# A change to a kernel

A Trainium2 kernel in Tile. Each change is traced through the code before it is run; then its result is given, and at the end why.

## The inputs

From the reference program:

~~~python
D_MODEL = 2048
BATCH = 1
SEQ = 256
DEPTH = 1
D_A = D_MODEL // 2
HEAD_SIZE = 64
N_HEADS_A = D_A // HEAD_SIZE
LORA_W = 64
LORA_A = 64
D_B = D_MODEL // 2
CONV_GROUPS = 16
CONV_WIDTH = 3
N_BRANCH = 2
RMS_EPS = 1e-6
GN_EPS = 64e-5
COLS_A = 3 * D_A + LORA_W + LORA_A
OFF_ZA = COLS_A
OFF_B = OFF_ZA + D_A
OFF_GATE = OFF_B + 4 * D_B
N_IN = OFF_GATE + N_BRANCH * D_MODEL
D_MIX = D_MODEL
D_HYENA = D_MIX // 2
D_ATTN = D_MIX - D_HYENA
N_DIFF_HEADS = 8
DIFF_HEAD_DIM = D_ATTN // (2 * N_DIFF_HEADS)
VAL_DIM = 2 * DIFF_HEAD_DIM
D_QK = 2 * N_DIFF_HEADS * DIFF_HEAD_DIM
D_IN = 3 * D_HYENA + 2 * D_QK + N_DIFF_HEADS * VAL_DIM
ROT_DIM = DIFF_HEAD_DIM // 4
ROPE_THETA = 500000.0
Q_BLOCK = 128
HYENA_ORDER = 2
SHORT_CONV = 3
FILTER_EMB = 33
FILTER_HIDDEN = 64
N_DIRS = 2
DECAY_TARGET = 1e-2
FAST_DECAY_PCT = 0.3
SLOW_DECAY_PCT = 1.5
MIN_DECAY = math.log(DECAY_TARGET) / SLOW_DECAY_PCT
MAX_DECAY = math.log(DECAY_TARGET) / FAST_DECAY_PCT
D_FF = 5632
LN_EPS = 1e-5
def setup_inputs(seed=0):
    out = dict(first_inputs(seed))
    for name, value in second_inputs(seed + 1).items():
        if name != "x":
            out[name + "_2"] = value
    return out
def setup_inputs(seed=0):
    import zlib
    import numpy as np
    out = dict(_drawn_inputs(seed))
    spreads = {}
    factors = {'ada_b': 3.705,
     'post_gain': 3.101,
     'w2': 3.316,
     'k_k': 8.0,
     'k_a': 3.841,
     'lnx_gain': 5.289,
     'lnx_bias': 8.0,
     'hyena_norm_g_2': 3.64,
     'lambda_q1_2': 4.078,
     'lambda_k1_2': 8.0,
     'lambda_k2_2': 8.0,
     'subln_g_2': 4.487,
     'ln2_b_2': 2.816,
     'ln3_b_2': 2.87}
    for name, (base, spread) in spreads.items():
        noise = np.random.default_rng([zlib.crc32(name.encode()), seed]).standard_normal(out[name].shape)
        drawn = base * np.exp(spread * noise) if base else spread * noise
        out[name] = __import__('jax').numpy.asarray(drawn.astype(out[name].dtype))
    for name, factor in factors.items():
        out[name] = (out[name] * factor).astype(out[name].dtype)
    return out
~~~

## The kernel

This version passes the check below. Parts that the changes do not touch are left out, as marked.

~~~python
import math
from contextlib import ExitStack
import numpy as np
import concourse.bass as bass
import concourse.tile as tile
from concourse import mybir
from concourse._compat import with_exitstack
F32 = mybir.dt.float32
F32R = mybir.dt.float32r
I32 = mybir.dt.int32
AF = mybir.ActivationFunctionType
ALU = mybir.AluOpType
AX = mybir.AxisListType
PSUM = bass.MemoryType.PSUM
DRAM = bass.MemoryType.DRAM
P = 128
D = 2048
T = 256
DA = 1024
DFF = 5632
NSLOT = 17
ALPHA = 2.0 ** 0.25
LAM_INIT = 0.8 - 0.6 * math.exp(0.0)
# ... lines 24 to 33 stand in the diff
    out = {}
    out["c_ident"] = np.eye(P, dtype=f)
    i = np.arange(P)
    q = np.arange(32)
    m = np.concatenate([q[:, None] < q[None, :], q[:, None] <= q[None, :]], axis=1)
    out["c_mask"] = np.tile(m, (4, 1)).astype(f)
    out["c_bd"] = ((i[:, None] // 64) == (i[None, :] // 64)).astype(f)
    sel = (i % 32 == 0).astype(f)
    out["c_sel"] = np.ascontiguousarray(sel[:, None])
    inv = 500000.0 ** (-np.arange(0, 16, 2) / 16.0)
    ang = np.arange(T)[:, None] * inv[None, :]
    cs = np.stack([np.cos(ang), np.sin(ang)], axis=1)
    out["c_rope"] = np.ascontiguousarray(
        cs.reshape(2, P, 2, 8).transpose(1, 0, 2, 3)
    ).astype(f)
# ... lines 49 to 55 left out
    deltas = np.abs(np.linspace(math.log(1e-2) / 1.5, math.log(1e-2) / 0.3, 1024))
# ... lines 57 to 67 left out
def block_kernel(ctx: ExitStack, tc: tile.TileContext, a: dict, y_out: bass.AP, dbg=None):
# ... lines 69 to 71 left out
    wp = ctx.enter_context(tc.tile_pool(name="wp", bufs=1))
    sp = ctx.enter_context(tc.tile_pool(name="sp", bufs=NSLOT))
    tp2 = ctx.enter_context(tc.tile_pool(name="tp2", bufs=1))
    mmp = ctx.enter_context(tc.tile_pool(name="mmp", bufs=4, space=PSUM))
    tpp = ctx.enter_context(tc.tile_pool(name="tpp", bufs=2, space=PSUM))
    dram = ctx.enter_context(tc.tile_pool(name="dram", bufs=1, space=DRAM))
    def dump(name, t):
        if dbg is not None and name in dbg:
            g_.dma_start(out=dbg[name], in_=t)
    def slot(shape, name, dt=F32):
        return sp.tile(shape, dt, tag="s", name=name)
    def big(name):
        return tp2.tile([P, 512], F32, tag="t2", bufs=3, name=name)
    def sml(name, n=256):
        return tp2.tile([P, n], F32, tag="t1", bufs=7, name=name)
    def evt(name, n=256):
        return tp2.tile([P, n], F32, tag="ev", bufs=4, name=name)
    def tiny(name, n=16):
        return tp2.tile([P, n], F32, tag="t0", bufs=8, name=name)
    turn = [0]
    def ps_tile(shape, name, tag=None):
        if tag is None:
            turn[0] ^= 1
            tag = turn[0]
        return tpp.tile(shape, F32, tag=("tp", "tq")[tag], name=name)
    def mm_tile(shape, name):
        return mmp.tile(shape, F32, tag="mm", name=name)
    def tt(out, x, y, op):
        return v_.tensor_tensor(out, x, y, op)
    def ts(out, x, s1, op0, s2=None, op1=None):
        if s2 is None:
            return v_.tensor_scalar(out, x, s1, None, op0)
        return v_.tensor_scalar(out, x, s1, s2, op0, op1)
    def stt(out, x, s, op0, y, op1):
        return v_.scalar_tensor_tensor(out, x, s, y, op0, op1)
    def act(out, x, f, **kw):
        return s_.activation(out, x, f, **kw)
    def split(x, hi, lo):
        act(hi, x, AF.Copy)
        tt(lo, x, hi.bitcast(F32), ALU.subtract)
    def cload(name, shape, src=None, eng=None):
# ... lines 113 to 135 stand in the diff
    sel = cload("c_sel", [P, 1])
    def packed(name, vecs, eng):
        rows = sum(ap.shape[0] for _, ap in vecs)
        assert rows <= P
        pk = sml(name, P)
        r = 0
        where = {}
        for key, ap in vecs:
            n = ap.shape[0]
            eng.dma_start(out=pk[r:r + n, :], in_=ap)
            where[key] = (r, n)
            r += n
        ps = ps_tile([P, P], name + "ps")
        te.transpose(ps[:, :rows], pk[:rows, :], ident[:rows, :rows])
# ... lines 150 to 172 left out
    def units(W, K, n0, nw):
        kr = 2048 // nw
        kh = kr // 2
        for k0 in range(0, K, kr):
            raw = wp.tile([P, 2048], F32, tag="raw", bufs=3, name="raw")
            rv = raw.rearrange("p (k n) -> p k n", n=nw)
            nc.sync.dma_start(
                out=rv,
                in_=W[k0 * P:(k0 + kr) * P, n0:n0 + nw].rearrange("(k p) n -> p k n", p=P),
            )
            for h in range(2):
                hi = wp.tile([P, 1024], F32R, tag="hi", bufs=3, name="hi")
                lo = wp.tile([P, 1024], F32R, tag="lo", bufs=3, name="lo")
                split(raw[:, h * 1024:(h + 1) * 1024], hi, lo)
                yield (
                    k0 + h * kh, kh,
                    hi.rearrange("p (k n) -> p k n", n=nw),
                    lo.rearrange("p (k n) -> p k n", n=nw),
                )
    def mm3(pt, x, hi, lo, t, kt, K):
        xh = x[:, 0, t * P:(t + 1) * P]
        xl = x[:, 1, t * P:(t + 1) * P]
# ... lines 195 to 201 stand in the diff
        while k < K:
            wide = first or (last and k + 6 >= K)
            n = min(6 if wide else 2, K - k)
            grp = [next(us) for _ in range(n // 2)]
            for seq in ([[0], [1]] if wide else [[0, 1]]):
                for k0, kh, hi, lo in grp:
                    for j in range(kh):
                        kt = k0 + j
                        x = xT(kt)
                        for t in seq:
                            mm3(pts[t], x, hi[:, j, :], lo[:, j, :], t, kt, K)
# ... lines 213 to 219 stand in the diff
            if kb and mid is not None:
                mid()
            for n in ns:
                for k0, kh, hi, lo in units(W[kb * P:ke * P], ke - kb, n * 512, 512):
                    for j in range(kh):
                        kt = kb + k0 + j
                        x = xT(kt)
                        for t in range(2):
# ... lines 228 to 234 stand in the diff
            for j in range(kh):
                kt = k0 + j
                x = xT(kt)
                te.matmul(pt, lhsT=hi[:, j, f * P:(f + 1) * P], rhs=x, start=kt == 0, stop=False)
                te.matmul(pt[:, 0, :], lhsT=lo[:, j, f * P:(f + 1) * P], rhs=x[:, 0, :],
# ... lines 240 to 254 stand in the diff
        return lambda kt: tiles[kt // 4][:, kt % 4]
    def put_T(src, dst, t):
        ps = ps_tile([P, 4, P], "putT")
        for i in range(4):
            te.transpose(ps[:, i, :], src[:, i * P:(i + 1) * P], ident)
        split(ps, dst[:, :, 0, t * P:(t + 1) * P], dst[:, :, 1, t * P:(t + 1) * P])
    def rsqrt(r, v, t):
        ts(r.bitcast(I32), v.bitcast(I32), 1, ALU.logical_shift_right)
        ts(r.bitcast(I32), r.bitcast(I32), -1, ALU.mult, 0x5F3759DF, ALU.add)
        for _ in range(3):
            tt(t, r, r, ALU.mult)
            stt(t, t, -0.5, ALU.mult, v, ALU.mult)
            stt(r, t, 1.5, ALU.add, r, ALU.mult)
    def rstd_of(out, ssum, scale, eps_):
# ... lines 269 to 273 left out
        ts(vt[:, :n], ssum, scale, ALU.mult, eps_, ALU.add)
# ... lines 275 to 285 left out
    def x_side():
# ... lines 287 to 290 left out
        for t in range(2):
# ... lines 292 to 295 left out
            for i in range(4):
                xs = big("xs")
                ts(xs, xn[t][:, i * 512:(i + 1) * 512], rs[:, t:t + 1], ALU.mult)
                ps = ps_tile([P, 4, P], "xT", 0)
# ... lines 300 to 305 left out
    def filter_side():
# ... lines 307 to 353 left out
        for o in range(2):
            oh = slice(o * 64, (o + 1) * 64)
            for ch in range(2):
                c5 = slice(ch * 512, (ch + 1) * 512)
# ... lines 358 to 360 left out
                for e in range(2):
                    for d in range(2):
# ... lines 363 to 365 left out
                        tt(ft[:, e, d, :], ps, dec[:, e, c5], ALU.mult)
                        if d == 1 and e == 0:
                            v_.memset(ft[0:1, e, 1, :], 0.0)
                        yield 0.6
                    tt(su[e], ft[:, e, 0, :], ft[:, e, 1, :], ALU.add)
                    tt(ft[:, e, 0, :], ft[:, e, 0, :], ft[:, e, 1, :], ALU.subtract)
                    yield 1.2
                for r in range(2):
                    ps = [ps_tile([P, 512], f"fk{e}", 0) for e in range(2)]
                    for e in range(2):
                        te.matmul(ps[e], lhsT=fwd_[:, e, r, :], rhs=ft[:, e, 0, :] if r else su[e],
                                  start=True, stop=True)
                    od = ft[:, r, 1, :]
                    act(od, ps[1], AF.Copy)
                    tt(K4[:, r, :], ps[0], od, ALU.add)
# ... lines 381 to 387 stand in the diff
            raw = wp.tile([P, 2048], F32, tag="raw", bufs=3, name="raw")
            rv = raw.rearrange("p (k n) -> p k n", n=512)
            nc.sync.dma_start(
                out=rv,
                in_=a["ada_w"][0, u * 512:(u + 1) * 512, n0:n0 + 512].rearrange("(k p) n -> p k n", p=P),
            )
            for g in range(4):
                te.matmul(pa[32 * g:32 * g + 32, :], lhsT=crep[:, u * 4 + g, :], rhs=rv[:, g, :],
                          start=u == 0, stop=u == 3)
            tick(ADA_SPARE)
        row = big("adarow")
        act(row, pa, AF.Copy)
        ps = ps_tile([P, 4], "adac", 1)
        for i in range(4):
            te.matmul(ps[:, i:i + 1], lhsT=row[:, i * P:(i + 1) * P], rhs=sel[:, 0:1], start=True, stop=True)
        return ps
    w_in = a["w_in"][0]
    def mixed(out, ps, m):
        s = evt("mixs")
        halves(s, ps)
        q = evt("mixq", 258)
# ... lines 409 to 414 stand in the diff
        return of(hT), w_in, 16, n0 + c * 512, 512, lambda f, ps: done(c * 4 + f, ps)
    pts0 = [mm_tile([P, 2, T], "pt") for _ in range(4)]
    us0 = units(w_in, 16, 0, 512)
    held = []
    def r0_products():
        while held:
            t_unit(pts0, of(hT), held.pop(0), 16, lambda f, ps: mixed(rm[:, f, :], ps, f))
    Gc = const.tile([P, 16], F32, name="Gc")
    Sc = const.tile([P, 16], F32, name="Sc")
    for n in range(4):
        c4 = slice(n * 4, n * 4 + 4)
        ps = ada_col(D + n * 512)
        tt(Gc[:, c4], ps, ad1[:, c4], ALU.add)
        tt(Gc[:, c4], Gc[:, c4], col["pre_gain"][:, c4], ALU.mult)
        r0_products()
# ... lines 430 to 436 stand in the diff
            ts(x, x, Gc[:, k:k + 1], ALU.mult, Sc[:, k:k + 1], ALU.add)
            split(x, hT[n][:, k % 4, 0, :], hT[n][:, k % 4, 1, :])
    for i in range(4):
        dump(f"hT{i}", hT[i].bitcast(F32))
    r0_products()
    def spectra_side():
        for (o, ch), K4 in K4s.items():
            nc.sync.dma_start(out=Kf[o, ch], in_=K4)
            yield 1.5
    col.update(packed("pk2", [
        ("conv_w", a["conv_w"][0].rearrange("w (r p) -> (w r) p", p=P)),
        ("hcw", a["hyena_conv_w_2"][0].rearrange("w (r p) -> (w r) p", p=P)),
        ("hcb", rows_of(a["hyena_conv_b_2"][0])),
    ], g_))
# ... lines 451 to 469 left out
    t_chunk(of(hT), w_in, 16, 3072, 128, lambda f, ps: mixed(xwa, ps, 24))
    def decay_side():
        dc.update({z: slot([P, 8, T], z) for z in ("Pd", "Pi", "Aa")})
        Pd, Pi, Aa = dc["Pd"], dc["Pi"], dc["Aa"]
        act(xwa[0:64, :], xwa[0:64, :], AF.Tanh)
        W = [slot([P, 8, T], f"W{i}") for i in range(2)]
        for j in range(8):
            js = slice(j * P, (j + 1) * P)
            pl = ps_tile([P, T], "pl", 0)
            te.matmul(pl, lhsT=lora[0:64, js], rhs=xwa[0:64, :], start=True, stop=True)
            act(W[0][:, j, :], pl, AF.Sigmoid, bias=col["w0"][:, j:j + 1])
            pA = ps_tile([P, T], "pA", 1)
            te.matmul(pA, lhsT=lora[64:128, js], rhs=xwa[64:128, :], start=True, stop=True)
            act(Aa[:, j, :], pA, AF.Sigmoid, bias=col["a0"][:, j:j + 1])
            yield 0.4
        e4 = 0.25 * math.exp(-0.5)
        st = slot([P, 8, T], "scan1")
        g_.memset(st, 0.0)
        for h in range(2):
            hs = slice(4 * h, 4 * h + 4)
            act(W[1][:, hs, :], W[0][:, hs, :], AF.Exp, scale=e4)
            act(W[0][:, hs, :], W[0][:, hs, :], AF.Exp, scale=-e4)
            for w, dst in ((W[0], Pd), (W[1], Pi)):
                wh = w[:, hs, :]
                act(wh, wh, AF.Square)
                act(wh, wh, AF.Square)
                w0_ = wh.rearrange("p j (c t) -> p (j c) t", t=32)[:, :, 0]
                s0_ = st[:, hs, :].rearrange("p j (c t) -> p (j c) t", t=32)[:, :, 0]
                v_.tensor_copy(s0_, w0_)
                v_.memset(w0_, 0.0)
                fl = [z.rearrange("p j t -> p (j t)") for z in (dst[:, hs, :], wh, st[:, hs, :])]
                v_.tensor_tensor_scan(fl[0], fl[1], fl[2], 0.0, ALU.mult, ALU.add)
                yield 1.4
            for j in range(4 * h, 4 * h + 4):
                z = sml("pinv")
                tt(z, Pd[:, j, :], Pi[:, j, :], ALU.mult)
                ts(z, z, -1.0, ALU.mult, 2.0, ALU.add)
                tt(Pi[:, j, :], Pi[:, j, :], z, ALU.mult)
                yield 0.9
            v_.tensor_copy(PC[:, hs, :], Pd[:, hs, :].rearrange("p j (c t) -> p j c t", t=32)[:, :, :, 31])
        dump("Pd", Pd)
        dump("Aa", Aa)
# ... lines 512 to 524 left out
    def k_side(hf):
# ... lines 526 to 530 left out
        AR.append(ar)
        pk = ps_tile([P, 4, 2, 2], "pnorm", 0)
        for g in range(4):
            j = 4 * hf + g
            sq = sml("ksq")
            act(sq, km[:, j, :], AF.Square, scale=col["k_k"][:, j:j + 1])
# ... lines 537 to 543 left out
        for g in range(4):
# ... lines 545 to 563 left out
            act(ka, Aa[:, j, :], AF.Identity, scale=col["k_a"][:, j:j + 1], bias=oka[:, j:j + 1])
# ... lines 565 to 567 left out
    def r_side(hf):
        for g in range(4):
            j = 4 * hf + g
            r = rm[:, j, :]
            tt(AR[hf][:, g, 1, :], r, dc["Pd"][:, j, :], ALU.mult)
            tt(r, r, km[:, j, :], ALU.mult)
            bdr = sml("bdr", 128)
            act(bdr, bd, AF.Copy, scale=col["r_k"][:, j:j + 1])
            pb = ps_tile([P, T], "pbon", 0)
            te.matmul(pb, lhsT=bdr, rhs=r, start=True, stop=True)
            act(r, pb, AF.Copy)
            yield 0.7
    def lr_side(hf):
        if not LR:
            LR["b"] = slot([P, 32, 64], "LRb")
            LR["k"] = slot([P, 32, 64], "LRk")
        for z in "bk":
            for m in range(2):
                ps = ps_tile([P, 8, 64], "plr", m)
                r = slice(64 * m, 64 * m + 64)
                for c in range(8):
                    for g in range(4):
                        te.matmul(
                            ps[32 * g:32 * g + 32, c, :].rearrange("p (a t) -> p a t", a=2),
                            lhsT=lt[z][r, 4 * hf + g, c * 32:c * 32 + 32],
                            rhs=AR[hf][r, g, :, c * 32:c * 32 + 32],
                            start=True, stop=True,
                        )
                o0 = hf * 16 + m * 8
                tt(LR[z][:, o0:o0 + 8, :], ps, mask.unsqueeze(1).to_broadcast([P, 8, 64]), ALU.mult)
                yield 0.7
    N = {}
    def nat_side(z, src):
        N[z] = slot([P, 8, 4, 64], "N" + z)
        for hf in range(2):
            yield from nat_half(src, N[z], hf)
    def bonus_side():
        for j in range(8):
            tt(rm[:, j, :], rm[:, j, :], vT[:, j, :], ALU.mult)
            yield 0.4
    sol = {}
    def solve_side():
        LX = slot([P, 2, 32, 32], "LX")
        Lp, X = LX[:, 0], LX[:, 1]
        TX = slot([P, 2, 1024], "TX")
        sol["S"] = TX[:, 0, :].rearrange("p (i j v) -> p i j v", i=2, j=8)
        sol["XT"] = XT = TX[:, 1, :].rearrange("p (c t) -> p c t", t=32)
        v_.transpose(Lp, LR["b"][:, :, 0:32].rearrange("p c t -> p t c"))
        g_.memset(X, 0.0)
        g_.memset(X.rearrange("p a b -> p (a b)")[:, 0:1024:33], 1.0)
        yield 1.2
        for t in range(1, 32):
            tm = TX[:, 0, 0:t * t].rearrange("p (j i) -> p j i", i=t)
            tt(tm, X[:, 0:t, 0:t].rearrange("p i j -> p j i"),
               Lp[:, t, 0:t].unsqueeze(1).to_broadcast([P, t, t]), ALU.mult)
            v_.tensor_reduce(X[:, t, 0:t], tm, AX.X, ALU.add)
            yield 0.2 + 0.0021 * t * t
        v_.transpose(XT.rearrange("p c t -> p t c"), X)
        yield 1.2
# ... lines 627 to 631 left out
    def by_m():
        hs = list(heads())
        return [hs[i * 4:i * 4 + 4] for i in range(4)]
    def chain_side():
        sol["Y"] = Y = slot([P, 8, 4, 64], "Y")
        Bn, Kn, Vn, XT = N["b"], N["k"], N["v"], sol["XT"]
        S = None
        for c in range(8):
            cs = slice(c * 32, c * 32 + 32)
            def cm(m):
                return (m // 2) * 16 + (m % 2) * 8 + c
            pz = [ps_tile([P, 2, 64], f"pz{i}", i) for i in range(2)]
            for hs in by_m():
                for m, g, hf, r, j, q in hs:
                    te.matmul(pz[m % 2][q, hf, :], lhsT=LR["k"][q, cm(m), 0:32], rhs=Vn[q, c, m, :],
                              start=True, stop=c == 0)
                if c:
                    for m, g, hf, r, j, q in hs:
                        te.matmul(pz[m % 2][q, hf, :], lhsT=AR[hf][r, g, 0, cs], rhs=S[r, j, :],
                                  start=False, stop=True)
# ... lines 652 to 664 stand in the diff
                for m, g, hf, r, j, q in heads():
                    te.matmul(pst[g][r, hf, :], lhsT=Kn[q, c, m, :], rhs=Vn[q, c, m, :], start=True, stop=False)
                    te.matmul(pst[g][r, hf, :], lhsT=Bn[q, c, m, :], rhs=U[q, m, :], start=False, stop=True)
                Sn = sol["S"][:, c % 2]
                pcb = PC[:, :, c].rearrange("p (h g) -> p h g", g=4)
                for g in range(4):
                    sg_ = Sn.rearrange("p (h g) v -> p h g v", g=4)[:, :, g, :]
                    if c:
                        so = S.rearrange("p (h g) v -> p h g v", g=4)[:, :, g, :]
                        tt(sg_, so, pst[g], ALU.add)
# ... lines 675 to 681 stand in the diff
                    te.matmul(py[m % 2][q, hf, :], lhsT=LR["k"][q, cm(m), 32:64], rhs=Vn[q, c, m, :],
                              start=True, stop=False)
                for m, g, hf, r, j, q in hs:
                    te.matmul(py[m % 2][q, hf, :], lhsT=LR["b"][q, cm(m), 32:64], rhs=U[q, m, :],
                              start=False, stop=c == 0)
                if c:
                    for m, g, hf, r, j, q in hs:
                        te.matmul(py[m % 2][q, hf, :], lhsT=AR[hf][r, g, 1, cs], rhs=S[r, j, :],
                                  start=False, stop=True)
# ... lines 691 to 698 stand in the diff
        Yv = Y.rearrange("p c m v -> p (c m) v")
        mu = tp2.tile([P, 32], F32, tag="gn", bufs=2, name="gmu")
        var = tp2.tile([P, 32], F32, tag="gn", bufs=2, name="gvar")
        ysq = slot([P, 32, 64], "ysq")
        for q in range(2):
            h = slice(16 * q, 16 * q + 16)
            v_.tensor_reduce(mu[:, h], Yv[:, h, :], AX.X, ALU.add)
            ts(mu[:, h], mu[:, h], 1.0 / 64, ALU.mult)
            yield 1.2
            tt(Yv[:, h, :], Yv[:, h, :], mu[:, h].unsqueeze(2).to_broadcast([P, 16, 64]), ALU.subtract)
            act(ysq[:, h, :], Yv[:, h, :], AF.Square)
            yield 1.1
            v_.tensor_reduce(var[:, h], ysq[:, h, :], AX.X, ALU.add)
            rstd_of(var[:, h], var[:, h], 1.0 / 64, GN_EPS)
# ... lines 713 to 715 left out
        for hf in range(2):
            ya = slot([P, 4, 2, T], f"yaT{hf}", F32R)
            yaT.append(ya)
            pss = []
            for cb in range(2):
# ... lines 721 to 724 left out
                pss.append(ps)
# ... lines 726 to 738 left out
    ybT = []
    def yb_side():
        for i in range(2):
            yb = slot([P, 4, 2, T], f"ybT{i}", F32R)
            ybT.append(yb)
            for g in range(4):
                split(bg[:, 4 * i + g, :], yb[:, g, 0, :], yb[:, g, 1, :])
                yield 0.4
        for i in range(2):
            dump(f"ybT{i}", ybT[i].bitcast(F32))
    gpl = []
    def gate_side():
        gp = slot([P, D], "gp")
        gpl.append(gp)
        def load(n, u):
            raw = wp.tile([P, 2048], F32, tag="raw", bufs=3, name="raw")
            rv = raw.rearrange("p (k n) -> p k n", n=512)
            n0 = 2 * D + n * 512
            nc.sync.dma_start(
                out=rv, in_=a["ada_w"][0, u * 512:(u + 1) * 512, n0:n0 + 512].rearrange("(k p) n -> p k n", p=P))
            return rv
        for n in range(4):
# ... lines 761 to 774 stand in the diff
            g_.dma_start(out=pg, in_=a["post_gain"][0, c5].partition_broadcast(P))
            ps = ps_tile([P, 512], "pgate")
            te.matmul(ps, lhsT=ones, rhs=gp[:, c5], start=True, stop=True)
# ... lines 778 to 803 stand in the diff
        s = evt("hbs")
        halves(s, ps)
        tt(u[:, 2:258], s, cg[:, j, :], ALU.mult)
        y = evt("cy")
        act(y, u[:, 2:258], AF.Copy, scale=col["conv_w"][:, 16 + j:17 + j])
# ... lines 809 to 821 stand in the diff
        for n in range(4):
            nat_chunk(of(hT), w_in, 16, base + n * 512,
                      lambda t, ps, n=n: act(dst[t][:, n * 512:(n + 1) * 512], ps, AF.Sigmoid))
    sgb = [slot([P, D], f"sgb{t}") for t in range(2)]
    gate_chunks(10368, sgb)
    za = slot([P, 8, T], "za")
    def za_done(j, ps):
        s = evt("zs")
        halves(s, ps)
# ... lines 831 to 852 stand in the diff
    for t in range(2):
        g_.dma_start(out=xr[t], in_=a["x"][0, t * P:(t + 1) * P, :])
    x1 = [slot([P, D], f"x1_{t}") for t in range(2)]
    x1T = xtiles("x1T")
    oss = const.tile([P, 2, 4], F32, name="oss")
    def wo_done(t, ps, n):
        c5 = slice(n * 512, (n + 1) * 512)
        jk = big("ojunk")
        act(jk, ps, AF.Square, accum_out=oss[:, t, n:n + 1])
        tt(x1[t][:, c5], ps, gp[:, c5], ALU.mult)
        if n == 3:
            rt = tiny("ort", 1)
            v_.tensor_reduce(rt, oss[:, t, :], AX.X, ALU.add)
            rstd_of(rt, rt, 1.0 / D, RMS_EPS)
# ... lines 867 to 870 left out
    for n in range(4):
        nat_chunk(of(mT), a["w_out"][0], 16, n * 512, lambda t, ps, n=n: wo_done(t, ps, n), last=n == 3)
    for t in range(2):
        dump(f"x1_{t}", x1[t])
    if dbg is not None and "stop1" in dbg:
# ... lines 876 to 881 left out
    def layer_norm_tail(t, res, stats, gb, nxt, last_out=None):
# ... lines 883 to 886 left out
        for i in range(4):
# ... lines 888 to 892 left out
            if last_out is not None:
# ... lines 894 to 896 left out
        if last_out is None:
            act(res[t], res[t], AF.Copy, scale=ALPHA)
    def ffn(xT, res, wg, wu, wd, key, nxt, last_out=None):
        hTs = []
        for c in range(DFF // 512):
# ... lines 902 to 905 left out
            nat_chunk(of(xT), wg, 16, c * 512, g_done, first=c == 0)
            ht = slot([P, 4, 2, T], f"hT_{key}{c}", F32R)
            hTs.append(ht)
# ... lines 909 to 911 left out
            nat_chunk(of(xT), wu, 16, c * 512, u_done)
        stats = const.tile([P, 2, 4, 6], F32, name="st_" + key)
        def d_done(t, ps, n):
            c5 = slice(n * 512, (n + 1) * 512)
            stt(res[t][:, c5], ps, 0.5, ALU.mult, res[t][:, c5], ALU.add)
            v_.bn_stats(stats[:, t, n, :], res[t][:, c5])
# ... lines 918 to 920 left out
        for n in range(4):
            nat_chunk(of(hTs), wd, DFF // P, n * 512, lambda t, ps, n=n: d_done(t, ps, n), last=n == 3)
# ... lines 923 to 929 left out
    for t in range(2):
        act(x1[t], x1[t], AF.Copy, scale=ALPHA)
    x2T_ = lazy("x2T")
    ffn(x1T, x1, a["ffn1_w_gate_2"][0], a["ffn1_w_up_2"][0], a["ffn1_w_down_2"][0], "ln1", x2T_)
    x2T, x2 = x2T_(), x1
    for i in range(4):
        dump(f"x2T{i}", x2T[i].bitcast(F32))
    w_in2 = a["w_in_2"][0]
    hv = [slot([P, 8, T], nm) for nm in ("hv", "hg1", "hg2")]
    def hy_done(z, j, ps):
        u = evt("hu", 258)
        g_.memset(u[:, 0:1], 0.0)
        g_.memset(u[:, 257:258], 0.0)
        s = u[:, 1:257]
        halves(s, ps)
        dst = hv[z][:, j, :]
        cw, jj = col["hcw"], 8 * z + j
# ... lines 947 to 952 stand in the diff
    g_.dma_start(out=hyx[:, 512:1024], in_=a["c_inv"].rearrange("p e r f -> p (e r f)"))
    un = hyx[:, 1024:2048].rearrange("p (e n) -> p e n", e=2)
    def hyena_side(o, h):
        K4 = slot([P, 4, 512], f"K4{o}{h}")
        g_.dma_start(out=K4, in_=Kf[o, h])
        for e in range(2):
            ps = ps_tile([P, 4, P], "toN", 0)
            for i in range(4):
                te.transpose(ps[:, i, :], hv[0][:, h * 4 + i, e::2], ident)
            act(un[:, e, :], ps.rearrange("p a b -> p (a b)"), AF.Copy)
        yield 0.5
        PM = slot([P, 4, 512], f"PM{o}{h}")
        for r in range(2):
            pe = [ps_tile([P, 512], f"hU{e}", 0) for e in range(2)]
# ... lines 967 to 1003 left out
    def hyena_norm():
        ya = [slot([P, 4, 2, T], f"yT2_{i}", F32R) for i in range(2)]
        pr = ps_tile([P, 2], "hrms", 0)
        for t in range(2):
            for j in range(8):
                sq = sml("hsq", P)
                act(sq, hv[0][:, j, t * P:(t + 1) * P], AF.Square)
                te.matmul(pr[:, t:t + 1], lhsT=sq, rhs=ones[:, 0:1], start=j == 0, stop=j == 7)
            yield 0.3
        R = tiny("hr", 2)
        rstd_of(R, pr, 1.0 / DA, LN_EPS)
        yield 0.8
        pb = ps_tile([P, T], "hrb", 0)
        for t in range(2):
            te.matmul(pb[:, t * P:(t + 1) * P], lhsT=R[:, t:t + 1].to_broadcast([P, P]), rhs=ident,
                      start=True, stop=True)
        hr = sml("hrs")
        act(hr, pb, AF.Copy)
        for j in range(8):
            w = sml("hyw")
            stt(w, hv[0][:, j, :], col["hng"][:, j:j + 1], ALU.mult, hr, ALU.mult)
            split(w, ya[j // 4][:, j % 4, 0, :], ya[j // 4][:, j % 4, 1, :])
            yield 0.8
        yT2.extend(ya)
        for i in range(2):
            dump(f"yT2_{i}", ya[i].bitcast(F32))
# ... lines 1030 to 1045 left out
        sinb = rope[:, t, 1, :].unsqueeze(1).to_broadcast([P, 8, 8])
        rp = sml("rp", 128).rearrange("p (i h d) -> p i h d", i=2, h=8)
        r1, r2 = rp[:, 0], rp[:, 1]
        x1_, x2_ = x[:, :, 0:8], x[:, :, 8:16]
        tt(r1, x2_, sinb, ALU.mult)
        tt(r2, x1_, sinb, ALU.mult)
        tt(x1_, x1_, cosb, ALU.mult)
        tt(x1_, x1_, r1, ALU.subtract)
        tt(x2_, x2_, cosb, ALU.mult)
        tt(x2_, x2_, r2, ALU.add)
    def qk_done(t, ps, i, h):
        x = big("qn")
        act(x, ps, AF.Copy)
        roped(x.rearrange("p (h d) -> p h d", d=64), t)
        pt = ps_tile([P, 4, P], "qkT", 1)
# ... lines 1061 to 1066 stand in the diff
    def score_side(hs):
        if not wT:
            wT.extend(slot([P, 8, 2, P], f"wT{t}") for t in range(2))
        for h in hs:
            for t in range(2):
                mx = tiny("mx", 2)
                e = big("ex").rearrange("p (m k) -> p m k", m=2)
                sm = tiny("sme", 2)
                for m in range(2):
                    r = slice(64 * m, 64 * m + 64)
                    pS = ps_tile([P, T], "pS", 1)
                    te.matmul(pS, lhsT=qkT[0][r, h, t * P:(t + 1) * P], rhs=qkT[1][r, h, :], start=True, stop=True)
                    v_.tensor_reduce(mx[:, m:m + 1], pS, AX.X, ALU.max)
                    ts(mx[:, m:m + 1], mx[:, m:m + 1], -0.125, ALU.mult)
                    act(e[:, m, :], pS, AF.Exp, scale=0.125, bias=mx[:, m:m + 1], accum_out=sm[:, m:m + 1])
                yield 0.8
                v_.reciprocal(sm, sm)
                tt(sm[:, 1:2], sm[:, 1:2], nlam, ALU.mult)
                ts(e[:, 0, :], e[:, 0, :], sm[:, 0:1], ALU.mult)
                stt(e[:, 0, :], e[:, 1, :], sm[:, 1:2], ALU.mult, e[:, 0, :], ALU.add)
                pw = ps_tile([P, 2, P], "pw", 1)
                for k in range(2):
                    te.transpose(pw[:, k, :], e[:, 0, k * P:(k + 1) * P], ident)
                act(wT[t][:, h], pw, AF.Copy)
                yield 0.8
    vn = []
    def attend_side():
        for hh in range(2):
            yb = slot([P, 4, 2, T], f"yT2_{2 + hh}", F32R)
            yT2.append(yb)
            for t in range(2):
                po = ps_tile([P, 4, P], "po", 1)
                for i in range(4):
                    h = hh * 4 + i
                    for k in range(2):
                        te.matmul(po[:, i, :], lhsT=wT[t][:, h, k, :], rhs=vn[0][:, k, h * P:(h + 1) * P],
                                  start=k == 0, stop=k == 1)
                xv = big("ao").rearrange("p (h d) -> p h d", d=P)
                act(xv, po, AF.Copy)
                f = big("aof")
                fv = f.rearrange("p (h d) -> p h d", d=P)
                sh = tiny("ash", 4)
                for i in range(4):
                    act(fv[:, i, :], xv[:, i, :], AF.Square, accum_out=sh[:, i:i + 1])
                rstd_of(sh, sh, 1.0 / P, LN_EPS)
                yield 1.0
                tt(xv, xv, sh.unsqueeze(2).to_broadcast([P, 4, P]), ALU.mult)
                ps = ps_tile([P, 4, P], "aoT", 1)
                for k in range(4):
                    te.transpose(ps[:, k, :], xv[:, k, :], ident)
                act(fv, ps, AF.Copy, scale=sub8)
                split(fv, yb[:, :, 0, t * P:(t + 1) * P], yb[:, :, 1, t * P:(t + 1) * P])
                yield 1.4
# ... lines 1120 to 1150 stand in the diff
        c5 = slice(n * 512, (n + 1) * 512)
        tt(x2[t][:, c5], ps, x2[t][:, c5], ALU.add)
        v_.bn_stats(st2[:, t, n, :], x2[t][:, c5])
        if n == 3:
            layer_norm_tail(t, x2, st2, gb2, x3T_())
    gb2 = ln_consts("ln2")
    nat_pair(of(yT2), a["w_out_2"][0], 16, 8, (0, 1), wo2_done, mid=flush)
    for n in range(2, 4):
        nat_chunk(of(yT2), a["w_out_2"][0], 16, n * 512, lambda t, ps, n=n: wo2_done(t, ps, n), last=n == 3)
    x3T = x3T_()
    for i in range(4):
        dump(f"x3T{i}", x3T[i].bitcast(F32))
    ffn(x3T, x2, a["ffn2_w_gate_2"][0], a["ffn2_w_up_2"][0], a["ffn2_w_down_2"][0], "ln3",
        lambda: None, last_out=y_out)
_INS = [
    "x", "c", "ada_w", "ada_b", "pre_gain", "post_gain", "w_in", "mu_shift", "w0", "w2", "a0", "a2",
    "k_k", "k_a", "r_k", "lnx_gain", "lnx_bias", "conv_w", "p_a", "p_b", "w_out", "ffn1_w_gate_2",
# ... lines 1168 to 1188 left out
~~~

## The check

Each version is built for the chip and then run in the instruction-level simulator with its race detector on. The run must end, and the outputs must be finite and agree with the reference within bounds. A version can fail by a data race, a semaphore race, a deadlock, NaN or inf, wrong values, a read of memory that it has not written, or a refusal by the build. The simulator fills memory that was never written with NaN and refuses most reads of bytes that still belong to an earlier tile. Tile gives a tile its slot at its first write; tiles of one tag take their slots in the order in which the code first writes them, while other ready work may be reordered; a deadlock over slots is found when the kernel is built.

## Change 1, to the kernel above

~~~diff
--- before.py
+++ after.py
@@ -24,10 +24,7 @@
 RMS_EPS = 1e-6
 GN_EPS = 64e-5
 LN_EPS = 1e-5
-NAT_SPARE = 1.2
-T_SPARE = 0.9
-ADA_SPARE = 1.6
-HY_SPARE = 1.0
+ADA_SPARE = 1.2
 MAGIC = 1.5 * 2.0 ** 23
 def constants():
     f = np.float32
@@ -113,23 +110,40 @@
         t = const.tile(shape, F32, name=name)
         (eng or nc.sync).dma_start(out=t, in_=a[name] if src is None else src)
         return t
-    sides = []
+    lanes = [[], []]
     credit = [0.0]
-    def tick(us):
-        credit[0] = min(credit[0] + us, 2.0)
-        while sides and credit[0] > 0:
-            c = next(sides[0], None)
-            if c is None:
-                sides.pop(0)
-            else:
-                credit[0] -= c
+    SPARE = 1.35
+    def side(lane, *gens):
+        lanes[lane] += gens
+    def charge(us):
+        credit[0] -= us
+    def tick(scale=1):
+        credit[0] = min(credit[0] + SPARE * scale, SPARE)
+        ready = [0, 1]
+        while credit[0] > 0 and ready:
+            for q in list(ready):
+                c = None
+                while lanes[q] and c is None:
+                    c = next(lanes[q][0], None)
+                    if c is None:
+                        lanes[q].pop(0)
+                if c is None:
+                    ready.remove(q)
+                    continue
+                credit[0] -= abs(c)
+                if c < 0:
+                    ready.remove(q)
+                if credit[0] <= 0:
+                    break
     def flush(upto=None):
-        while sides:
-            g = sides.pop(0)
-            for _ in g:
-                pass
-            if g is upto:
-                return
+        for q in lanes:
+            if upto is None or upto in q:
+                while q:
+                    g = q.pop(0)
+                    for _ in g:
+                        pass
+                    if g is upto:
+                        return
     crow = sml("crow", P)[0:16, :]
     nc.sync.dma_start(out=crow, in_=a["c"].rearrange("o (r p) -> (o r) p", p=P))
     ident = cload("c_ident", [P, P])
@@ -195,7 +209,7 @@
         te.matmul(pt, lhsT=xh, rhs=hi, start=kt == 0, stop=False)
         te.matmul(pt, lhsT=xh, rhs=lo, start=False, stop=False)
         te.matmul(pt, lhsT=xl, rhs=hi, start=False, stop=kt == K - 1)
-    def nat_chunk(xT, W, K, n0, done, first=False, last=False, spare=NAT_SPARE):
+    def nat_chunk(xT, W, K, n0, done, first=False, last=False):
         pts = [mm_tile([P, 512], "pn") for _ in range(2)]
         us = units(W, K, n0, 512)
         k = 0
@@ -213,7 +227,7 @@
                             if kt == K - 1:
                                 done(t, pts[t])
             k += n
-            tick(spare * (n // 2))
+            tick(n // 2)
     def nat_pair(xT, W, K, Kh, ns, done, mid=None):
         pts = {n: [mm_tile([P, 512], "pn") for _ in range(2)] for n in ns}
         for kb, ke in ((0, Kh), (Kh, K)):
@@ -228,7 +242,7 @@
                             mm3(pts[n][t], x, hi[:, j, :], lo[:, j, :], t, kt, K)
                             if kt == K - 1:
                                 done(t, pts[n][t], n)
-                    tick(NAT_SPARE)
+                    tick()
     def t_unit(pts, xT, unit, K, done):
         k0, kh, hi, lo = unit
         for f, pt in enumerate(pts):
@@ -240,15 +254,16 @@
                           start=False, stop=kt == K - 1)
             if k0 + kh == K:
                 done(f, pt)
-    def t_chunk(xT, W, K, n0, nw, done, spare=T_SPARE):
+    def t_chunk(xT, W, K, n0, nw, done):
         pts = [mm_tile([P, 2, T], "pt") for _ in range(nw // P)]
         for unit in units(W, K, n0, nw):
             t_unit(pts, xT, unit, K, done)
-            tick(spare)
+            tick()
     def halves(out, ps):
         t = evt("hsum")
         act(t, ps[:, 1, :], AF.Copy)
         tt(out, ps[:, 0, :], t, ALU.add)
+        charge(0.4)
     def xtiles(name):
         return [slot([P, 4, 2, T], f"{name}{i}", F32R) for i in range(4)]
     def of(tiles):
@@ -381,7 +396,7 @@
                     tt(K4[:, 2 + r, :], ps[0], od, ALU.subtract)
                     yield 1.2
     xsd = x_side()
-    sides += [xsd, filter_side()]
+    side(0, xsd, filter_side())
     def ada_col(n0):
         pa = ps_tile([P, 512], "pada", 1)
         for u in range(4):
@@ -409,6 +424,7 @@
         g_.memset(q[:, 0:1], 0.0)
         act(q[:, 1:257], s, AF.Copy, scale=col["mu"][:, m:m + 1])
         stt(out, s, omu[:, m:m + 1], ALU.mult, q[:, 0:256], ALU.add)
+        charge(0.4)
     hT = xtiles("hT")
     rm = slot([P, 8, T], "rm")
     def part(n0, done, c):
@@ -430,7 +446,7 @@
         held += [next(us0) for _ in range(2)]
         ps = ada_col(n * 512)
         tt(Sc[:, c4], ps, col["ada_shift"][:, c4], ALU.add)
-        if n == 0 and xsd in sides:
+        if n == 0:
             flush(xsd)
         for k in range(4 * n, 4 * n + 4):
             x = xraw[k // 8][:, k % 8, :]
@@ -652,13 +668,13 @@
             Z = sml("Z").rearrange("p (h m v) -> p h m v", h=2, m=2)
             for i in range(2):
                 v_.tensor_copy(Z[:, :, i, :], pz[i])
-            yield 1.0
+            yield -0.4
             pu = ps_tile([P, 4, 64], "pu", 0)
             for m, g, hf, r, j, q in heads():
                 te.matmul(pu[q, m, :], lhsT=XT[q, cm(m), :], rhs=Z[q, hf, m % 2, :], start=True, stop=True)
             U = sml("U").rearrange("p (m v) -> p m v", m=4)
             v_.tensor_copy(U, pu)
-            yield 1.0
+            yield -0.35
             Sn = None
             if c < 7:
                 pst = [ps_tile([P, 2, 64], f"pst{g}", g % 2) for g in range(4)]
@@ -675,7 +691,7 @@
                     else:
                         v_.tensor_copy(sg_, pst[g])
                 tt(Sn, Sn, PC[:, :, c].unsqueeze(2).to_broadcast([P, 8, 64]), ALU.mult)
-                yield 1.6
+                yield -1.4
             py = [ps_tile([P, 2, 64], f"py{i}", i) for i in range(2)]
             for hs in by_m():
                 for m, g, hf, r, j, q in hs:
@@ -691,8 +707,9 @@
             for i in range(2):
                 act(Y[:, c, i::2, :], py[i], AF.Copy)
             S = Sn
-            yield 0.8
+            yield 0.1
         dump("Y", Y)
+        side(1, gate_side())
     yaT = []
     def norm_side():
         Y = sol["Y"]
@@ -761,14 +778,14 @@
             c5 = slice(n * 512, (n + 1) * 512)
             for u in range(4):
                 rv = load(n, u)
-                yield 1.0
+                yield -0.01
                 for g in range(4):
                     k = u * 4 + g
                     if k:
                         stt(gp[:, c5], rv[:, g, :], ccol[:, k:k + 1], ALU.mult, gp[:, c5], ALU.add)
                     else:
                         ts(gp[:, c5], rv[:, g, :], ccol[:, 0:1], ALU.mult)
-                yield 2.0
+                yield -2.65
             gb_ = big("gateb")
             g_.dma_start(out=gb_, in_=adab[2 * D + n * 512:2 * D + (n + 1) * 512].partition_broadcast(P))
             pg = big("postg")
@@ -778,26 +795,26 @@
             tt(gb_, gb_, ps, ALU.add)
             tt(gp[:, c5], gb_, pg, ALU.mult)
             yield 1.2
-    sides += [spectra_side(), decay_side()]
+    side(0, spectra_side(), decay_side())
     t_chunk(*part(0, lambda j, ps: mixed(rm[:, j, :], ps, j), 1))
     km = slot([P, 8, T], "km")
     for c in range(2):
         t_chunk(*part(1024, lambda j, ps: mixed(km[:, j, :], ps, 8 + j), c))
-        sides += [k_side(c), r_side(c), lr_side(c)]
+        side(0, k_side(c), r_side(c), lr_side(c))
     def bk_side():
         yield from nat_side("b", lt["b"])
         yield from nat_side("k", lt["k"])
-    sides.append(bk_side())
+    side(0, bk_side())
     vT = slot([P, 8, T], "vT")
     for c in range(2):
         t_chunk(*part(2048, lambda j, ps: mixed(vT[:, j, :], ps, 16 + j), c))
-    sides += [nat_side("v", vT), bonus_side(), solve_side(), chain_side(), gate_side()]
+    side(0, nat_side("v", vT), bonus_side(), solve_side(), chain_side())
     bg = slot([P, 8, T], "bg")
     for c in range(2):
-        t_chunk(*part(4224, lambda j, ps: halves(bg[:, j, :], ps), c), spare=1.1)
+        t_chunk(*part(4224, lambda j, ps: halves(bg[:, j, :], ps), c))
     cg = slot([P, 8, T], "cg")
     for c in range(2):
-        t_chunk(*part(5248, lambda j, ps: halves(cg[:, j, :], ps), c), spare=1.1)
+        t_chunk(*part(5248, lambda j, ps: halves(cg[:, j, :], ps), c))
     def hb_done(j, ps):
         u = evt("u", 258)
         g_.memset(u[:, 0:2], 0.0)
@@ -809,13 +826,15 @@
         stt(y, u[:, 1:257], col["conv_w"][:, 8 + j:9 + j], ALU.mult, y, ALU.add)
         stt(y, u[:, 0:256], col["conv_w"][:, j:j + 1], ALU.mult, y, ALU.add)
         tt(bg[:, j, :], bg[:, j, :], y, ALU.mult)
+        charge(1.4)
     def zb_done(j, ps):
         s = evt("zbs")
         halves(s, ps)
         act(s, s, AF.Silu)
         tt(bg[:, j, :], s, bg[:, j, :], ALU.mult)
+        charge(0.35)
     for c in range(2):
-        t_chunk(*part(6272, hb_done, c), spare=0.5)
+        t_chunk(*part(6272, hb_done, c))
     for c in range(2):
         t_chunk(*part(7296, zb_done, c))
     def gate_chunks(base, dst):
@@ -831,22 +850,22 @@
         act(za[:, j, :], s, AF.Silu)
     for c in range(2):
         t_chunk(*part(3200, za_done, c))
-    sides += [norm_side(), yb_side()]
-    yb_gen = sides[-1]
+    ybs = yb_side()
+    side(0, norm_side(), ybs)
     sga = [slot([P, D], f"sga{t}") for t in range(2)]
     gate_chunks(8320, sga)
-    if yb_gen in sides:
-        flush(yb_gen)
+    flush(ybs)
     mT = xtiles("mT")
     for n in range(4):
         c5 = slice(n * 512, (n + 1) * 512)
         nat_chunk(of(yaT), a["p_a"][0], 8, n * 512,
-                  lambda t, ps, c5=c5: tt(sga[t][:, c5], sga[t][:, c5], ps, ALU.mult), spare=0.8)
+                  lambda t, ps, c5=c5: (tt(sga[t][:, c5], sga[t][:, c5], ps, ALU.mult), charge(0.6)))
         def pb_done(t, ps, c5=c5, n=n):
             tt(sgb[t][:, c5], sgb[t][:, c5], ps, ALU.mult)
             tt(sga[t][:, c5], sga[t][:, c5], sgb[t][:, c5], ALU.add)
             put_T(sga[t][:, c5], mT[n], t)
-        nat_chunk(of(ybT), a["p_b"][0], 8, n * 512, pb_done, spare=0.8)
+            charge(1.9)
+        nat_chunk(of(ybT), a["p_b"][0], 8, n * 512, pb_done)
     flush()
     gp = gpl[0]
     xr = [slot([P, D], f"xr{t}") for t in range(2)]
@@ -947,6 +966,7 @@
         act(dst, s, AF.Identity, scale=cw[:, 24 + jj:25 + jj], bias=col["hcb"][:, jj:jj + 1])
         stt(dst, u[:, 0:256], cw[:, jj:jj + 1], ALU.mult, dst, ALU.add)
         stt(dst, u[:, 2:258], cw[:, 48 + jj:49 + jj], ALU.mult, dst, ALU.add)
+        charge(0.8)
     hyx = slot([P, 2048], "hyx")
     fwd, cinv = [hyx[:, i * 512:(i + 1) * 512].rearrange("p (e r f) -> p e r f", e=2, r=2) for i in range(2)]
     g_.dma_start(out=hyx[:, 0:512], in_=a["c_fwd"].rearrange("p e r f -> p (e r f)"))
@@ -1061,6 +1081,7 @@
         for k in range(4):
             te.transpose(pt[:, k, :], x[:, k * P:(k + 1) * P], ident)
         act(qkT[i][:, h * 4:h * 4 + 4, t * P:(t + 1) * P], pt, AF.Copy)
+        charge(0.7)
     def qk_chunk(i, h, **kw):
         nat_chunk(of(x2T), w_in2, 16, 3072 + i * 1024 + h * 512, lambda t, ps: qk_done(t, ps, i, h), **kw)
     wT = []
@@ -1120,31 +1141,31 @@
         for i in range(2, 4):
             dump(f"yT2_{i}", yT2[i].bitcast(F32))
     def hy_chunk(z, h):
-        t_chunk(of(x2T), w_in2, 16, z * 1024 + h * 512, 512, lambda f, ps: hy_done(z, 4 * h + f, ps), spare=HY_SPARE)
+        t_chunk(of(x2T), w_in2, 16, z * 1024 + h * 512, 512, lambda f, ps: hy_done(z, 4 * h + f, ps))
     qk_chunk(0, 0, first=True)
     hy_chunk(0, 0)
     hy_chunk(1, 0)
-    sides.append(hyena_side(0, 0))
+    side(0, hyena_side(0, 0))
     hy_chunk(2, 0)
-    sides.append(hyena_side(1, 0))
+    side(0, hyena_side(1, 0))
     qk_chunk(1, 0)
-    sides.append(score_side(range(4)))
+    side(1, score_side(range(4)))
     hy_chunk(0, 1)
     hy_chunk(1, 1)
-    sides.append(hyena_side(0, 1))
+    side(0, hyena_side(0, 1))
     hy_chunk(2, 1)
-    sides.append(hyena_side(1, 1))
+    side(0, hyena_side(1, 1))
     qk_chunk(0, 1)
     qk_chunk(1, 1)
-    sides += [hyena_norm(), score_side(range(4, 8))]
-    nsd = sides[-2]
+    nsd = hyena_norm()
+    side(0, nsd)
+    side(1, score_side(range(4, 8)))
     vn.append(slot([P, 2, 1024], "vn"))
     for h in range(2):
         nat_chunk(of(x2T), w_in2, 16, 5120 + h * 512,
                   lambda t, ps, h=h: act(vn[0][:, t, h * 512:(h + 1) * 512], ps, AF.Copy))
-    sides.append(attend_side())
-    if nsd in sides:
-        flush(nsd)
+    side(1, attend_side())
+    flush(nsd)
     st2 = const.tile([P, 2, 4, 6], F32, name="st_ln2")
     x3T_ = lazy("x3T")
     def wo2_done(t, ps, n):
~~~

### Trace

1. The hunks, in order.
   - Constants: only `ADA_SPARE = 1.2` stays.
   - Scheduler: `lanes[0]` and `lanes[1]` replace `sides`; `charge` added; `tick` and `flush` rewritten.
   - `nat_chunk`, `t_chunk`: the `spare` argument goes; `nat_pair`: `tick(NAT_SPARE)` becomes `tick()`.
   - `halves`, `mixed`, `hb_done`, `zb_done`, `hy_done`, `qk_done`, p_a/p_b callbacks: `charge` calls.
   - `xsd` flush: its guard goes.
   - `chain_side`: negative yields, and `side(1, gate_side())` at its end.
   - `gate_side`: new yields. It touches tags `raw`, `t2`, `tp`/`tq` and slot `gp`.
   - Phase one enqueues on lane 0; `flush(ybs)`.
   - Phase two: hyena work on lane 0, `score_side` and `attend_side` on lane 1.
   No engine operand, shape or pool size changes.

2. Does `tick` terminate? With `tick()`, credit is at most 1.35. A positive yield subtracts its cost. A negative one subtracts `abs(c)` and removes its lane for this tick. An empty lane is removed too. With the chain at `-0.4`, credit goes 1.35 → 0.95, lane 0 leaves `ready`, lane 1 is empty and leaves, and the loop ends. For `tick(ADA_SPARE)` the sum 1.62 is capped at 1.35. Every pass lowers credit or shortens `ready`. It ends.

3. Are all calls consistent? `charge` and `tick` are defined before `halves` is called. The lambda `(tt(...), charge(0.6))` runs both calls. The printed calls that passed `spare` have lost it. `gate_side` is looked up when `chain_side` finishes, by which time it is defined. Closed.

4. Does `flush` still deliver each result before its reader? `flush(xsd)` does nothing if `xsd` has already been popped, which is the old guarded case. If it is present, lane 0 drains through it and returns. `flush(ybs)` drains lane 0 through `norm_side` and `ybs`, so `yaT` and `ybT` are written before p_a and p_b.

5. Is `gpl[0]` filled at `gp = gpl[0]`? `gate_side` enters lane 1 only when the chain ends. The chain precedes `ybs` in lane 0, so at the latest `flush(ybs)` runs it and appends the gate. The following bare `flush()` visits lane 0, then lane 1, and exhausts it. `gp` is complete before `wo_done` reads it.

6. Phase two, data order. `score_side(range(4))` is queued after `qk_chunk(0, 0)` and `qk_chunk(1, 0)`, which write heads 0 to 3. The second score follows both head 4 to 7 chunks. `attend_side` is queued after both `vn` chunks and behind both scores in lane 1, so all of `wT` comes first. Tile then orders the accesses from the traced code.

7. Can lane 1 append to `yT2` before `hyena_norm` extends it, swapping K blocks? `attend_side` is appended, then `flush(nsd)` runs with no tick between. Lane 0 drains through `yT2.extend(ya)`. Only `nat_pair` ticks can start attend. The first half reads kt 0 to 7, thus `yT2[0]` and `yT2[1]`; `mid=flush` completes attend before kt 8. The order holds.

8. Can the two lanes starve each other of PSUM? Hyena and its norm use tag 0 in the printed lines; score, attend and `qk_done` use tag 1. `pS`, `pw`, `po` and `aoT` are each read before a yield. `hyena_norm` holds `pr` across yields in `tp`, and lane 1 does not use it. The banks are 4 + 2 + 2 = 8, unchanged. In phase one, `pgate` can land beside `norm_side`'s `pss`, whose handling is partly omitted; `pgate` itself is consumed without a yield by `tt(gb_, gb_, ps, ALU.add)`. The printed lines show no cycle.

9. Shared SBUF tags. Score holds `ex` and its statistics over one yield, and attend holds `ao` and `aof`. After resuming, none needs a new `t2` tile before finishing with the old ones, so a waiting later tile can be served. `gate_side` holds one `raw` of three across `yield -0.01`. A weight stream may hold one half-used `raw`; the next makes three. In the first wide group, `raw` A is finished and B is half used, so the same count holds.

10. Slots in phase one, with slower sides. The supply per eight-tick chunk is 10.8, less charges: 7.6 for `mixed`, 9.2 for `bg` and `cg`, 3.6 for `hb`, 7.8 for `zb`. After `spectra_side` is queued: 7.6 + 15.2 + 15.2 + 18.4 + 18.4 + 7.2 + 15.6 = about 98 by the end of zb, and another 43 over the four `sgb` chunks. The known costs are spectra 6, decay 16, solve about 30.5 and bonus 3.2; the k, r, lr and nat sides are partly omitted. A rough total puts chain start near 90 to 100, around the first `sgb` chunk. The old rates give about 94 there, much the same.

11. Does that start allow a slot cycle? While solving with `sgb` live: hT 4, rm, bg, AR 2, LR 2, N 3, TX, LX, sgb 2 = 17. `Y` then takes the slot of `LX`, released without needing `Y`: 17 again. `za` would be the 18th only while the chain runs, but the chain needs no later slot after `Y`, so `za` merely waits. The chain has at most 3 negative yields per c, 7 * 3 + 2 = 23 in all, so it fits in the 32 `sgb` ticks. `Y` after `za` in the code would need about 40 units of extra delay.

12. After the chain: hT 4, Y, rm, bg, sgb 2, za, sga 2, gp, ysq = 14. Later sga 2, sgb 2, yaT 2, ybT 2, gp, mT 4 = 13. Moving `gp` beside the norm fits.

13. Slots in phase two: x2T 4, x2 2, hv 3, hyx, qkT 2, wT 2, K4, PM = 16, and `vn` makes 17. `ya` comes after hyena frees hyx, K4 and PM: 14 + 2 = 16. Attend's tiles follow the last use of x2T. The previous order also had `wT` live during the second hyena pair. Omitted hyena lines might add a slot; nothing printed does.

14. Weighing. Arithmetic is unchanged; only interleaving moves. The riskiest new access is the lane-1 append to `yT2`, closed by `flush(nsd)` directly after `side(1, attend_side())`. Next is `gpl[0]`, closed by the bare `flush()`. What remains is a slot deadlock if the omitted costs delay `Y` far more than estimated. The forecast is a pass.

Verdict before the run: it passes the check (chance of passing: 82 in 100).

### Result

The version passed the check.

## Why change 1 passed

A near version deadlocked:

~~~text
DeadlockException: Deadlock detected!
Tile Y_5076 (needed by I-5266, InstActivation from kernel.py::105) is waiting for a slot of tag 's' of pool 'sp' (bufs=17); all of that tag's slots are held by AR0_1667, AR1_2335, LRb_2135, LRk_2136, Nb_3171, Nk_3354, Nv_3495, TX_4047, bg_2457, gp_2537, hT0_113, hT1_114, hT2_115, hT3_116, rm_117, sgb0_4583, sgb1_4584.
Tile pz0_5504 (needed by I-5506, InstMatmult from kernel.py::662) is waiting for a slot of tag 'tp' of pool 'tpp' (bufs=2); all of that tag's slots are held by py0_5232, py0_5450.
[cut]
~~~

From that version to this one:

~~~diff
--- before.py
+++ after.py
@@ -710,4 +710,5 @@
             yield 0.1
         dump("Y", Y)
+        side(1, gate_side())
     yaT = []
     def norm_side():
@@ -809,5 +810,4 @@
         t_chunk(*part(2048, lambda j, ps: mixed(vT[:, j, :], ps, 16 + j), c))
     side(0, nat_side("v", vT), bonus_side(), solve_side(), chain_side())
-    side(1, gate_side())
     bg = slot([P, 8, T], "bg")
     for c in range(2):
@@ -851,9 +851,9 @@
     for c in range(2):
         t_chunk(*part(3200, za_done, c))
-    side(0, norm_side())
-    side(1, yb_side())
+    ybs = yb_side()
+    side(0, norm_side(), ybs)
     sga = [slot([P, D], f"sga{t}") for t in range(2)]
     gate_chunks(8320, sga)
-    flush()
+    flush(ybs)
     mT = xtiles("mT")
     for n in range(4):
~~~

The tightest place is tag `s` of pool `sp`, which has 17 slots. If the chain starts so late that `Y` is first written after both `sgb` tiles, these are live at that write: hT 4, rm, bg, AR 2, LR 2, N 3, TX and sgb 2, which is 16. `LX` is finished by then, so `Y` is the 17th.

The line that keeps this right is `side(1, gate_side())` after `dump("Y", Y)`. `gp` is then traced after every write of `Y` in `chain_side`.

The near version queued `gate_side` on lane 1 before the `bg` chunks, so `gp` took its slot early: its number in the message, 2537, follows that of `bg` (2457) and precedes those of the three N tiles and `TX`. Its message lists the same 16 tiles plus `gp_2537`, and `Y_5076` waits. The waiting I-5266 is an `InstActivation`, likely `act(Y[:, c, i::2, :], py[i], AF.Copy)`. `py0_5232` and `py0_5450` then keep both `tp` banks, and `pz0_5504` waits as well. `gp` is read only in the gate's own work and in `wo_done`, which lies behind the chain, so nothing frees it.

The rule comes from the task's statement on slots and from the message: slots go in code order of first write, and a cycle over them is found at build.

Results still arrive in time. `flush(ybs)` drains lane 0 through the chain, norm and yb. The later bare `flush()` finishes the gate before `gp = gpl[0]`.

On a chip. No chip run of this version is shown, and a pass in the simulator leaves that open.

The trace in hindsight. The forecast was right. Step 11 has the count that matters: its 17 tiles are the message's list with `LX` in place of `gp`, so once `LX` is finished there is room for `Y`. Step 5 supplies the order, the gate entering only when the chain ends.

Step 7 is false in "Only `nat_pair` ticks can start attend": `mid=flush` can start it too if lane 1 still holds score work.

Step 10 is wrong to count the r and lr sides among the partly omitted ones: `r_side` and `lr_side` are printed whole, and their yields add up to 5.6 each over both halves.

Steps 8 and 10 to 13 rested partly on left-out lines; the start of the chain "near 90 to 100" and the "40 units" margin in step 11 are estimates. The pass settles the doubt in step 14 about a slot deadlock for this build, but not the size of that margin.

To carry over. When side work is moved to another lane in a kernel with a full slot tag, list the tiles live at each first write in the new traced order, and check that a long-lived tile such as `gp` is not first written before one the chain still needs.
